# A change to a kernel

A Trainium2 kernel in Tile for eight cores. Each change is traced through the code before it is run; then its result is given, and at the end why.

## The reference

~~~python
import math
import jax, jax.numpy as jnp
from jax import lax
import numpy as np
D_MODEL = 1024
BATCH = 1
SEQ = 1024
DEPTH = 1
CHUNK = 64
Q_BLOCK = 128
EPS = 1e-6
D_MIX = D_MODEL
CONV_W = D_MIX // 4
CONV_K = 3
DIFF_HEADS = 4
DIFF_DH = D_MIX // 16
DIFF_DV = 2 * DIFF_DH
DIFF_W = DIFF_HEADS * DIFF_DV
GLA_HEADS = 4
GLA_DK = D_MIX // 16
GLA_DV = D_MIX // 16
GLA_W = GLA_HEADS * GLA_DV
GLA_RANK = 16
GLA_TAU = 16.0
D_FF = 4 * D_MODEL
SIZES = (CONV_W, CONV_W, CONV_W,
         DIFF_HEADS * 2 * DIFF_DH, DIFF_HEADS * 2 * DIFF_DH, DIFF_W,
         GLA_HEADS * GLA_DK, GLA_HEADS * GLA_DK, GLA_W, GLA_W, GLA_RANK)
D_IN = sum(SIZES)
SPLITS = tuple(int(s) for s in np.cumsum(SIZES)[:-1])
kernel_name = 'hybrid_conv_diffattn_gla_block'
def rms_norm(x, g):
    xf = x.astype(jnp.float32)
    y = xf * lax.rsqrt(jnp.mean(jnp.square(xf), axis=-1, keepdims=True) + EPS)
    return (y * g.astype(jnp.float32)).astype(x.dtype)
def short_conv(u, b_gate, c_gate, w):
    z = c_gate * u
    y = lax.conv_general_dilated(z, w.astype(z.dtype)[:, None, :], window_strides=(1,),
                                 padding=[(CONV_K - 1, 0)],
                                 dimension_numbers=('NWC', 'WIO', 'NWC'),
                                 feature_group_count=CONV_W)
    return b_gate * y
def diff_attention(q, k, v, q_g, k_g, lam, sub_g, lam_init):
    bsz, seq = q.shape[0], q.shape[1]
    q = rms_norm(q, q_g).astype(jnp.float32) * (DIFF_DH ** -0.5)
    k = rms_norm(k, k_g).astype(jnp.float32)
    v = v.astype(jnp.float32)
    nb = seq // Q_BLOCK
    qb = jnp.moveaxis(q.reshape(bsz, nb, Q_BLOCK, DIFF_HEADS, 2, DIFF_DH), 1, 0)
    pos = jnp.arange(seq)
    key_chunk = pos // CHUNK
    slopes = jnp.asarray([2.0 ** (-8.0 * (h + 1) / DIFF_HEADS) for h in range(DIFF_HEADS)],
                         dtype=jnp.float32)
    def block(args):
        q_blk, i = args
        tq = i * Q_BLOCK + jnp.arange(Q_BLOCK)
        dist = jnp.abs(tq[:, None] - pos[None, :]).astype(jnp.float32)
        visible = key_chunk[None, :] <= (tq // CHUNK)[:, None]
        bias = jnp.where(visible[None], -slopes[:, None, None] * dist[None], -jnp.inf)
        s = jnp.einsum('bqhcd,bkhcd->bchqk', q_blk, k) + bias
        p = jax.nn.softmax(s, axis=-1)
        a = p[:, 0] - lam * p[:, 1]
        return jnp.einsum('bhqk,bkhe->bqhe', a, v)
    o = lax.map(block, (qb, jnp.arange(nb)))
    o = jnp.moveaxis(o, 0, 1).reshape(bsz, seq, DIFF_HEADS, DIFF_DV)
    return rms_norm(o, sub_g) * (1.0 - lam_init)
def gla(q, k, v, g_out, a_lr, a_w, a_b, norm_g):
    bsz, seq = q.shape[0], q.shape[1]
    nc = seq // CHUNK
    shp_k = (bsz, nc, CHUNK, GLA_HEADS, GLA_DK)
    log_a = jax.nn.log_sigmoid((a_lr @ a_w + a_b).astype(jnp.float32)) / GLA_TAU
    b = jnp.cumsum(log_a.reshape(shp_k), axis=2)
    b_last = b[:, :, -1]
    qf = q.astype(jnp.float32).reshape(shp_k) * (GLA_DK ** -0.5)
    kf = k.astype(jnp.float32).reshape(shp_k)
    vf = v.astype(jnp.float32).reshape(bsz, nc, CHUNK, GLA_HEADS, GLA_DV)
    q_in = qf * jnp.exp(b)
    k_in = kf * jnp.exp(-b)
    k_end = kf * jnp.exp(b_last[:, :, None] - b)
    causal = jnp.tril(jnp.ones((CHUNK, CHUNK), dtype=bool))
    att = jnp.where(causal, jnp.einsum('bcthd,bcshd->bchts', q_in, k_in), 0.0)
    o_intra = jnp.einsum('bchts,bcshe->bcthe', att, vf)
    kv = jnp.einsum('bcshd,bcshe->bchde', k_end, vf)
    def step(state, inp):
        dec, kv_c = inp
        return dec[..., None] * state + kv_c, state
    s0 = jnp.zeros((bsz, GLA_HEADS, GLA_DK, GLA_DV), jnp.float32)
    _, s_prev = lax.scan(step, s0, (jnp.moveaxis(jnp.exp(b_last), 1, 0), jnp.moveaxis(kv, 1, 0)))
    o_inter = jnp.einsum('bcthd,bchde->bcthe', q_in, jnp.moveaxis(s_prev, 0, 1))
    o = (o_intra + o_inter).reshape(bsz, seq, GLA_HEADS, GLA_DV)
    o = rms_norm(o, norm_g).reshape(bsz, seq, GLA_W)
    return o * jax.nn.silu(g_out.astype(jnp.float32))
def setup_float32(seed: int = 0) -> dict:
    key = jax.random.key(0)
    ks = jax.random.split(key, 15)
    def nrm(k, shape, scale):
        return jax.random.normal(k, shape, jnp.float32) * scale
    return {
        'x': nrm(ks[0], (BATCH, SEQ, D_MODEL), 1.0),
        'ln1_g': 1.0 + nrm(ks[1], (DEPTH, D_MODEL), 0.02),
        'w_in': nrm(ks[2], (DEPTH, D_MODEL, D_IN), D_MODEL ** -0.5),
        'conv_w': nrm(ks[3], (DEPTH, CONV_K, CONV_W), CONV_K ** -0.5),
        'q_norm_g': 1.0 + nrm(ks[4], (DEPTH, DIFF_DH), 0.02),
        'k_norm_g': 1.0 + nrm(ks[5], (DEPTH, DIFF_DH), 0.02),
        'diff_lambda': nrm(ks[6], (DEPTH, 4, DIFF_DH), 0.1),
        'diff_subln_g': 1.0 + nrm(ks[7], (DEPTH, DIFF_DV), 0.02),
        'gla_alpha_w': nrm(ks[8], (DEPTH, GLA_RANK, GLA_HEADS * GLA_DK), GLA_RANK ** -0.5),
        'gla_alpha_b': nrm(ks[9], (DEPTH, GLA_HEADS * GLA_DK), 0.01),
        'gla_norm_g': 1.0 + nrm(ks[10], (DEPTH, GLA_DV), 0.02),
        'w_out': nrm(ks[11], (DEPTH, D_MIX, D_MODEL), D_MIX ** -0.5),
        'ln2_g': 1.0 + nrm(ks[12], (DEPTH, D_MODEL), 0.02),
        'w_mlp1': nrm(ks[13], (DEPTH, D_MODEL, D_FF), D_MODEL ** -0.5),
        'w_mlp2': nrm(ks[14], (DEPTH, D_FF, D_MODEL), D_FF ** -0.5),
    }
def reference_float32(x, ln1_g, w_in, conv_w, q_norm_g, k_norm_g, diff_lambda, diff_subln_g,
              gla_alpha_w, gla_alpha_b, gla_norm_g, w_out, ln2_g, w_mlp1, w_mlp2):
    bsz, seq = x.shape[0], x.shape[1]
    for l in range(DEPTH):
        h = rms_norm(x, ln1_g[l])
        z = h @ w_in[l]
        (u, c_b, c_c, d_q, d_k, d_v, g_q, g_k, g_v, g_g, g_a) = jnp.split(z, SPLITS, axis=-1)
        y_conv = short_conv(u, c_b, c_c, conv_w[l])
        lam_init = 0.8 - 0.6 * math.exp(-0.3 * l)
        lp = diff_lambda[l].astype(jnp.float32)
        lam = jnp.exp(jnp.sum(lp[0] * lp[1])) - jnp.exp(jnp.sum(lp[2] * lp[3])) + lam_init
        y_diff = diff_attention(d_q.reshape(bsz, seq, DIFF_HEADS, 2, DIFF_DH),
                                d_k.reshape(bsz, seq, DIFF_HEADS, 2, DIFF_DH),
                                d_v.reshape(bsz, seq, DIFF_HEADS, DIFF_DV),
                                q_norm_g[l], k_norm_g[l], lam, diff_subln_g[l], lam_init)
        y_gla = gla(g_q, g_k, g_v, g_g, g_a, gla_alpha_w[l], gla_alpha_b[l], gla_norm_g[l])
        y = jnp.concatenate([y_conv.astype(x.dtype),
                             y_diff.reshape(bsz, seq, DIFF_W).astype(x.dtype),
                             y_gla.astype(x.dtype)], axis=-1)
        x = x + y @ w_out[l]
        h2 = rms_norm(x, ln2_g[l])
        x = x + jnp.square(jax.nn.relu(h2 @ w_mlp1[l])) @ w_mlp2[l]
    return x
_drawn_inputs = setup_float32
def setup_float32(seed=0):
    import zlib
    import numpy as np
    out = dict(_drawn_inputs(seed))
    spreads = {}
    factors = {'q_norm_g': 7.083,
     'k_norm_g': 6.072,
     'diff_subln_g': 5.63,
     'gla_alpha_b': 8.0,
     'gla_norm_g': 8.0,
     'ln2_g': 3.605}
    for name, (base, spread) in spreads.items():
        noise = np.random.default_rng([zlib.crc32(name.encode()), seed]).standard_normal(out[name].shape)
        drawn = base * np.exp(spread * noise) if base else spread * noise
        out[name] = __import__('jax').numpy.asarray(drawn.astype(out[name].dtype))
    for name, factor in factors.items():
        out[name] = (out[name] * factor).astype(out[name].dtype)
    return out
def setup_inputs():
    return {k: jnp.asarray(v).astype(jnp.bfloat16) for k, v in setup_float32(0).items()}
def reference(**inputs):
    out = reference_float32(**{k: v.astype(jnp.float32) for k, v in inputs.items()})
    return jax.tree.map(lambda v: v.astype(jnp.bfloat16), out)
~~~

## The kernel

This version passes the check below. Parts that the changes do not touch are left out, as marked.

~~~python
import ml_dtypes
import numpy as np
import concourse.bass as bass
from concourse import mybir
BF = mybir.dt.bfloat16
F32 = mybir.dt.float32
F32R = mybir.dt.float32r
ACTF = mybir.ActivationFunctionType
ALU = mybir.AluOpType
# ... lines 10 to 15 stand in the diff
        "gla_alpha_w": (None, None, ("core_a", "core_b")),
        "gla_alpha_b": (None, ("core_a", "core_b")),
    }
# ... lines 19 to 28 stand in the diff
        slope = 2.0 ** (-2.0 * (c // 2 + 1))
        q, k = p[:, None], p[None, :]
        d = np.where(k > q, -2.0 * slope * (k - q), 0.0)
        d = np.where((k // 64) > (q // 64), -30000.0, d)
# ... lines 33 to 36 left out
def kernel(tc, ins, outs):
# ... lines 38 to 43 left out
    w_in = ins["w_in"][0].rearrange("(k p) f -> p k f", p=128)
    w_out = ins["w_out"][0].rearrange("(k p) f -> p k f", p=128)
    w1d = ins["w_mlp1"][0].rearrange("(k p) f -> p k f", p=128)
    w2d = ins["w_mlp2"][0].rearrange("(k p) f -> p k f", p=128)
    xr = x.rearrange("(t p) d -> p t d", p=128)
# ... lines 49 to 52 left out
    with sb_cm as sb, ov_cm as ov, psa_cm as psa, pss_cm as pss:
        def bank(shape, dt=F32):
            return psa.tile(shape, dt, tag="a", name="pa")
        def bank2(shape=(128, 1024), dt=F32):
            return pss.tile(list(shape), dt, tag="s", name="ps")
        wo = sb.tile([128, 8, 1024], BF, name="wo")
        w1 = sb.tile([128, 8, 4096], BF, name="w1")
# ... lines 60 to 107 stand in the diff
            xown = sb.tile([128, 1024], BF, name="xown")
            nc.sync.dma_start(out=lamb[:], in_=ins["diff_lambda"][0].rearrange("(o a) b -> o a b", o=1).to_broadcast([128, 4, 64]))
            nc.sync.dma_start(out=gd[:, 0:1], in_=ins["diff_subln_g"][0].rearrange("(p o) -> p o", o=1))
            nc.sync.dma_start(out=gd[0:64, 1:2], in_=ins["gla_norm_g"][0].rearrange("(p o) -> p o", o=1))
# ... lines 112 to 121 left out
            nc.vector.memset(onesb[:], 1.0)
            epst = sb.tile([128, 1], F32, name="epst")
# ... lines 124 to 135 stand in the diff
            vv = pa.tile([128, 8], F32, name="vv")
            lnv = pa.tile([128, 8], F32, name="lnv")
# ... lines 138 to 145 stand in the diff
            SA = sb.tile([128, 8, 96], BF, name="SA")
# ... lines 147 to 157 stand in the diff
            kin = pa.tile([64, 1024], BF, name="kin")
            kt = pa.tile([128, 8, 64], BF, name="kt")
            att = pa.tile([128, 8, 128], BF, name="att")
            sc0 = pa.tile([64, 32, 16], F32, name="sc0")
# ... lines 162 to 164 left out
            def gb(n, k0=0, k1=8):
                return g1[:, k0:k1].unsqueeze(2).to_broadcast([128, k1 - k0, n])
            T = {}
            def tr(i):
# ... lines 169 to 172 left out
                dst = xT[:, :, i * 128:(i + 1) * 128]
# ... lines 174 to 177 left out
            def stat(i):
                junk = wk.tile([128, 1024], BF, tag="junk", name="junk")
                nc.scalar.activation(out=junk[:], in_=X[i // 2][:, i % 2, :], func=ACTF.Square, accum_out=ss[:, i:i + 1])
            def rstd(n):
                s4 = slice(4 * n, 4 * n + 4)
                nc.vector.tensor_scalar(out=vv[:, s4], in0=ss[:, s4], scalar1=1.0 / 1024, scalar2=EPS, op0=ALU.mult, op1=ALU.add)
                nc.scalar.activation(out=lnv[:, s4], in_=vv[:, s4], func=ACTF.Ln)
# ... lines 185 to 191 stand in the diff
            def qk_mm(n):
                ps = bank([128, 512])
                T["qk", n] = ps
# ... lines 195 to 210 left out
            def qk_out(n):
                ps, rs = T["qk", n], T["rs"]
                nc.vector.scalar_tensor_tensor(out=kaug[0:64, half(n)], in0=ps[64:128, :], scalar=gqk[64:128, 0:1],
                                               in1=rs[64:128, :], op0=ALU.mult, op1=ALU.mult)
                nc.vector.tensor_tensor(out=qaug[0:64, half(n)], in0=ps[0:64, :], in1=rs[0:64, :], op=ALU.mult)
            def rbc(n):
# ... lines 217 to 249 stand in the diff
                pos = 0
                while pos < i * 128:
                    w = min(512, i * 128 - pos)
                    nc.tensor.matmul(S[:, pos:pos + w], lhsT=qs, rhs=kaug[:, pos:pos + w], start=True, stop=True)
# ... lines 254 to 259 left out
            def maxrow(n):
                mr = bank([1, 512])
                for a in range(4):
# ... lines 263 to 269 stand in the diff
                q1 = (n + 1) * 512
                S = bank2()
# ... lines 272 to 289 left out
            def pv(i):
                n = i // 4
                O = bank([128, 129])
                for j in range(i + 1):
                    P, off, qlo = PT[(n, j)]
                    a = off + i * 128 - qlo
                    nc.tensor.matmul(O[:], lhsT=P[:, a:a + 128], rhs=V[:, j, 1:130], start=(j == 0), stop=(j == i))
                rl = wk.tile([128, 1], F32, tag="rl", bufs=2, name="rl")
                nc.vector.reciprocal(out=rl[:], in_=O[:, 0:1])
                nc.vector.tensor_scalar(out=SD[:, i, :], in0=O[:, 1:129], scalar1=rl[:, 0:1], scalar2=None, op0=ALU.mult)
# ... lines 300 to 306 stand in the diff
                nc.scalar.activation(out=e1[:], in_=alf, func=ACTF.Abs)
                nc.vector.tensor_scalar(out=mn[:], in0=alf, scalar1=0.0, scalar2=None, op0=ALU.min)
                nc.scalar.activation(out=e1[:], in_=e1[:], func=ACTF.Exp, scale=-1.0)
                nc.scalar.activation(out=e1[:], in_=e1[:], func=ACTF.Ln, bias=1.0)
                T["e1"], T["mn"] = e1, mn
            def alpha_out():
                nc.vector.tensor_tensor(out=la[:].rearrange("p a b -> p (a b)"), in0=T["mn"][:], in1=T["e1"][:], op=ALU.subtract)
            def cums():
                bT = bank2()
# ... lines 316 to 327 stand in the diff
                for i in range(8):
                    nc.tensor.matmul(ap_[:, i * 128:(i + 1) * 128], lhsT=kin[:, i * 128:(i + 1) * 128],
                                     rhs=qin[:, i * 128:(i + 1) * 128], start=True, stop=True)
# ... lines 331 to 343 left out
            def gout():
                og = bank([128, 8, 32])
                for i in range(8):
                    nc.tensor.matmul(og[:, i, :], lhsT=att[:, i, :], rhs=V[:, i, 130:162], start=True, stop=False)
                    for c in range(2):
                        nc.tensor.matmul(og[64 * c:64 * c + 64, i, :], lhsT=qin[:, i * 128 + 64 * c:i * 128 + 64 * c + 64],
                                         rhs=Sb[:, 2 * i + c, :], start=False, stop=True)
# ... lines 351 to 359 stand in the diff
                ge = wk.tile([128, 8, 32], F32, tag="ge", name="ge")
                nc.gpsimd.tensor_scalar(out=gc[:], in0=V[:, :, 162:194], scalar1=-80.0, scalar2=None, op0=ALU.max)
                nc.scalar.activation(out=ge[:], in_=gc[:], func=ACTF.Exp, scale=-1.0)
# ... lines 363 to 377 stand in the diff
                nc.vector.memset(epst[:], EPS)
# ... lines 379 to 392 stand in the diff
                tr(1)
                nc.vector.tensor_tensor(out=wt[:], in0=wqk[:], in1=gb(128), op=ALU.mult)
                nc.vector.tensor_copy(out=wqh[:], in_=wt[:])
                tr(2)
                nc.vector.tensor_tensor(out=wql[:], in0=wt[:], in1=wqh[:], op=ALU.subtract)
# ... lines 398 to 489 stand in the diff
            nc.vector.tensor_reduce(out=lsum[:], in_=lpr[:], axis=AX.X, op=ALU.add)
            lex = pb.tile([128, 2], F32, name="lex")
            nc.scalar.activation(out=lex[:], in_=lsum[:], func=ACTF.Exp)
            nlam = pb.tile([128, 1], F32, name="nlam")
            nc.vector.scalar_tensor_tensor(out=nlam[:], in0=lex[:, 1:2], scalar=-0.2, in1=lex[:, 0:1], op0=ALU.add, op1=ALU.subtract)
            gdf = pb.tile([128, 2], F32, name="gdf")
            nc.vector.tensor_scalar(out=gdf[:, 0:1], in0=gd[:, 0:1], scalar1=0.8, scalar2=None, op0=ALU.mult)
            nc.vector.tensor_copy(out=gdf[:, 1:2], in_=gd[:, 1:2])
            yT = pb.tile([128, 8, 128], BF, name="yT")
# ... lines 499 to 541 stand in the diff
                    nc.tensor.matmul(wp[:, ns], lhsT=yT[:, k, :], rhs=wo[:, k, ns], start=False, stop=(k == 5))
                nc.vector.tensor_tensor(out=x1b[:, ns], in0=wp[:, ns], in1=xown[:, ns], op=ALU.add)
            hT = pb.tile([128, 8, 128], BF, name="hT")
# ... lines 545 to 552 left out
            ss2 = pb.tile([128, 1], F32, name="ss2")
            junk2 = wk.tile([128, 1024], BF, tag="junk", name="junk")
            nc.scalar.activation(out=junk2[:], in_=x1[:], func=ACTF.Square, accum_out=ss2[:])
# ... lines 556 to 562 stand in the diff
                    ff = f * 8 + j
                    for k in range(8):
                        nc.tensor.matmul(mp[:, j * 128:(j + 1) * 128], lhsT=w1[:, k, ff * 128:(ff + 1) * 128],
                                         rhs=hT[:, k, :], start=(k == 0), stop=(k == 7))
# ... lines 567 to 582 stand in the diff
~~~

## The check

Each version is built for the chip and then run in the instruction-level simulator with its race detector on. The run must end, and the outputs must be finite and agree with the reference within bounds. A version can fail by a data race, a semaphore race, a deadlock, NaN or inf, wrong values, a read of memory that it has not written, or a refusal by the build. The simulator fills memory that was never written with NaN and refuses most reads of bytes that still belong to an earlier tile. Tile gives a tile its slot at its first write; tiles of one tag take their slots in the order in which the code first writes them, while other ready work may be reordered; a deadlock over slots is found when the kernel is built.

## Change 1, to the kernel above

~~~diff
--- before.py
+++ after.py
@@ -10,6 +10,7 @@
 AX = mybir.AxisListType
 GROUP = [list(range(8))]
 EPS = 1e-6
+PIECES = ((0, 256), (256, 256), (512, 384), (896, 128))
 def input_shard_spec():
     return {
         "conv_w": (None, None, ("core_a", "core_b", "hbm")),
@@ -19,10 +20,11 @@
 def _tables():
     p = np.arange(128)
     same = (p[:, None] // 64) == (p[None, :] // 64)
-    ident = np.eye(128)
+    ext = np.zeros((128, 258))
+    ext[p, p + 2] = 1.0
     tri = (same & (p[:, None] <= p[None, :])).astype(np.float64)
     blk = same.astype(np.float64) / 64.0
-    common = np.concatenate([ident, tri, blk], axis=1).astype(np.float32)
+    common = np.concatenate([ext, tri, blk], axis=1).astype(np.float32)
     dmat = np.zeros((8, 128, 256), np.float32)
     krow = np.zeros((8, 1024), np.float32)
     for c in range(8):
@@ -60,48 +62,49 @@
         pa_cm = tc.sbuf_pool(name="pa", bufs=1)
         wk_cm = tc.sbuf_pool(name="wk", bufs=1)
         with pa_cm as pa, wk_cm as wk:
-            nc.scalar.add_instruction(mybir.InstLoadActFuncSet(name=nc.get_next_instruction_name(), ins=[], outs=[], act_func_set_id=6))
-            common = sb.tile([128, 384], BF, name="common")
+            X = [ov.tile([128, 2, 1024], BF, name=f"X{c}", offset=4096 * c) for c in range(4)]
+            for a in range(2):
+                nc.sync.dma_start(out=X[0][:, a, :], in_=xr[:, a, :])
+            common = sb.tile([128, 514], BF, name="common")
             nc.scalar.dma_start(out=common[:], in_=common_d[:, :])
-            ident, tri, blk = common[:, 0:128], common[:, 128:256], common[:, 256:384]
-            X = [ov.tile([128, 2, 1024], BF, name=f"X{c}", offset=4096 * c) for c in range(4)]
-            for c in range(4):
-                (nc.sync if c % 2 else nc.scalar).dma_start(out=X[c][:], in_=xr[:, 2 * c:2 * c + 2, :])
-            g1 = pa.tile([128, 8], BF, name="g1")
-            nc.scalar.dma_start(out=g1[:], in_=ins["ln1_g"][0].rearrange("(k p) -> p k", p=128))
+            ident, tri, blk = common[:, 2:130], common[:, 258:386], common[:, 386:514]
             pid_sp = nc.sync.partition_id()
             hoff = (pid_sp // 2)
             wqk = ov.tile([128, 8, 128], BF, name="wqk", offset=32768)
             wg = ov.tile([128, 8, 128], BF, name="wg", offset=34816)
-            wuc = ov.tile([128, 8, 80], BF, name="wuc", offset=40448)
-            wn = ov.tile([128, 8, 224], BF, name="wn", offset=36864)
+            wn = ov.tile([128, 8, 304], BF, name="wn", offset=36864)
             dm = pa.tile([128, 256], BF, name="dm")
             nc.sync.dma_start(out=wqk[:, :, 0:64], in_=w_in[:, :, bass.ds(768 + pid_sp * 64, 64)])
             nc.sync.dma_start(out=wqk[:, :, 64:128], in_=w_in[:, :, bass.ds(1280 + pid_sp * 64, 64)])
-            nc.sync.dma_start(out=wuc[:, :, 64:80], in_=w_in[:, :, 3328:3344])
-            nc.sync.dma_start(out=wuc[:, :, 0:32], in_=w_in[:, :, bass.ds(pid_sp * 32, 32)])
-            nc.sync.dma_start(out=wuc[:, :, 32:64], in_=w_in[:, :, bass.ds(512 + pid_sp * 32, 32)])
+            g1 = pa.tile([128, 8], BF, name="g1")
+            nc.scalar.dma_start(out=g1[:], in_=ins["ln1_g"][0].rearrange("(k p) -> p k", p=128))
+            for c in range(1, 4):
+                nc.scalar.dma_start(out=X[c][:], in_=xr[:, 2 * c:2 * c + 2, :])
+            nc.scalar.add_instruction(mybir.InstLoadActFuncSet(name=nc.get_next_instruction_name(), ins=[], outs=[], act_func_set_id=6))
+            nc.sync.dma_start(out=wn[:, :, 0:128], in_=w_in[:, :, bass.ds(1792 + hoff * 128, 128)])
+            nc.sync.dma_start(out=wn[:, :, 128:160], in_=w_in[:, :, bass.ds(2816 + pid_sp * 32, 32)])
+            nc.sync.dma_start(out=wn[:, :, 160:192], in_=w_in[:, :, bass.ds(3072 + pid_sp * 32, 32)])
+            nc.sync.dma_start(out=wn[:, :, 192:224], in_=w_in[:, :, bass.ds(256 + pid_sp * 32, 32)])
+            nc.sync.dma_start(out=wn[:, :, 224:256], in_=w_in[:, :, bass.ds(pid_sp * 32, 32)])
+            nc.sync.dma_start(out=wn[:, :, 256:288], in_=w_in[:, :, bass.ds(512 + pid_sp * 32, 32)])
+            nc.sync.dma_start(out=wn[:, :, 288:304], in_=w_in[:, :, 3328:3344])
             qaug = pa.tile([128, 1024], F32R, name="qaug")
             kaug = pa.tile([128, 1024], F32R, name="kaug")
             nc.vector.memset(kaug[64:128, :].bitcast(F32), 0.0)
             nc.vector.memset(kaug[96:97, :].bitcast(F32), 1.0)
+            nc.sync.dma_start(out=wg[:, :, 0:64], in_=w_in[:, :, bass.ds(2304 + hoff * 64, 64)])
+            nc.sync.dma_start(out=wg[:, :, 64:128], in_=w_in[:, :, bass.ds(2560 + hoff * 64, 64)])
             nc.sync.dma_start(out=dm[:], in_=dmat_d[bass.ds(pid_sp, 1), :, :].rearrange("o p f -> (o p) f"))
             nc.sync.dma_start(out=kaug[64:65, :].bitcast(F32), in_=krow_d[bass.ds(pid_sp, 1), :])
-            nc.sync.dma_start(out=wg[:, :, 0:64], in_=w_in[:, :, bass.ds(2304 + hoff * 64, 64)])
-            nc.sync.dma_start(out=wg[:, :, 64:128], in_=w_in[:, :, bass.ds(2560 + hoff * 64, 64)])
-            nc.sync.dma_start(out=wn[:, :, 0:128], in_=w_in[:, :, bass.ds(1792 + hoff * 128, 128)])
-            nc.sync.dma_start(out=wn[:, :, 128:160], in_=w_in[:, :, bass.ds(2816 + pid_sp * 32, 32)])
-            nc.sync.dma_start(out=wn[:, :, 160:192], in_=w_in[:, :, bass.ds(3072 + pid_sp * 32, 32)])
-            nc.sync.dma_start(out=wn[:, :, 192:224], in_=w_in[:, :, bass.ds(256 + pid_sp * 32, 32)])
             qg = pa.tile([128, 2], BF, name="qg")
             nc.gpsimd.dma_start(out=qg[64:128, 0:1], in_=ins["q_norm_g"][0].rearrange("(p o) -> p o", o=1))
             nc.gpsimd.dma_start(out=qg[64:128, 1:2], in_=ins["k_norm_g"][0].rearrange("(p o) -> p o", o=1))
-            aw = pa.tile([128, 64], BF, name="aw")
-            nc.gpsimd.memset(aw[64:96, :], 0.0)
-            nc.gpsimd.dma_start(out=aw[64:80, :], in_=ins["gla_alpha_w"][0])
-            nc.gpsimd.dma_start(out=aw[80:81, :], in_=ins["gla_alpha_b"][0:1, :])
-            cw = pa.tile([32, 3], BF, name="cw")
-            nc.gpsimd.dma_start(out=cw[:], in_=ins["conv_w"][0].rearrange("k c -> c k"))
+            aw = pa.tile([32, 64], BF, name="aw")
+            nc.gpsimd.memset(aw[:], 0.0)
+            nc.gpsimd.dma_start(out=aw[0:16, :], in_=ins["gla_alpha_w"][0])
+            nc.gpsimd.dma_start(out=aw[16:17, :], in_=ins["gla_alpha_b"][0:1, :])
+            cwb = pa.tile([128, 3, 32], BF, name="cwb")
+            nc.gpsimd.dma_start(out=cwb[:], in_=ins["conv_w"][0:1, :, :].to_broadcast([128, 3, 32]))
             lamb = sb.tile([128, 4, 64], BF, name="lamb")
             gd = sb.tile([128, 3], BF, name="gd")
             g2 = sb.tile([128, 8], BF, name="g2")
@@ -124,12 +127,12 @@
             epsb = pa.tile([128, 128], BF, name="epsb")
             gqk = pa.tile([128, 1], F32, name="gqk")
             sgn = pa.tile([128, 1], F32, name="sgn")
+            g1f = pa.tile([128, 8], F32, name="g1f")
             wt = pa.tile([128, 8, 128], F32, tag="wt", name="wt")
             wqh = pa.tile([128, 8, 128], BF, name="wqh")
             wql = pa.tile([128, 8, 128], BF, name="wql")
             wgs = pa.tile([128, 8, 128], BF, name="wgs")
-            wus = pa.tile([128, 8, 80], BF, name="wus")
-            wns = pa.tile([128, 8, 224], BF, name="wns")
+            wns = pa.tile([128, 8, 304], BF, name="wns")
             xT = ov.tile([128, 8, 1024], BF, name="xT", offset=16384)
             ss = pa.tile([128, 8], F32, name="ss")
             rr = pa.tile([128, 8], F32, name="rr")
@@ -138,8 +141,7 @@
             diagr = pa.tile([128, 8, 128], BF, name="diagr")
             diagv = pa.tile([128, 8, 128], BF, name="diagv")
             R = pa.tile([128, 1024], BF, name="R")
-            R2 = pa.tile([32, 1024], F32, name="R2")
-            V = pa.tile([128, 8, 226], BF, name="V")
+            V = pa.tile([128, 8, 306], BF, name="V")
             negm = pa.tile([128, 8], F32, name="negm")
             nmh = pa.tile([128, 8], BF, name="nmh")
             nml = pa.tile([128, 8], BF, name="nml")
@@ -147,11 +149,11 @@
             SD = sb.tile([128, 8, 128], BF, name="SD")
             RA = sb.tile([128, 8, 96], BF, name="RA")
             RD = sb.tile([128, 8, 128], BF, name="RD")
-            U = pa.tile([64, 512], F32, name="U")
-            Z = pa.tile([32, 1026], BF, name="Z")
-            aT = pa.tile([128, 1024], BF, name="aT")
-            wd = pa.tile([32, 3, 32], BF, name="wd")
-            cwf = pa.tile([32, 3], F32, name="cwf")
+            z = pa.tile([128, 8, 32], BF, name="z")
+            zk = pa.tile([128, 8, 3, 32], BF, name="zk")
+            EBR = pa.tile([128, 1024], BF, name="EBR")
+            ebias = pa.tile([128, 1], F32, name="ebias")
+            aT = pa.tile([32, 1024], BF, name="aT")
             la = pa.tile([128, 8, 64], BF, name="la")
             EB = pa.tile([128, 1024], F32, tag="wt", name="EB")
             qin = pa.tile([64, 1024], BF, name="qin")
@@ -185,7 +187,7 @@
                 nc.scalar.activation(out=rr[:, s4], in_=lnv[:, s4], func=ACTF.Exp, scale=-0.5)
                 nc.vector.tensor_tensor(out=diagv[:, s4, :], in0=ident.unsqueeze(1).to_broadcast([128, 4, 128]),
                                         in1=vv[:, s4].unsqueeze(2).to_broadcast([128, 4, 128]), op=ALU.mult)
-                nc.vector.tensor_tensor(out=diagr[:, s4, :], in0=ident.unsqueeze(1).to_broadcast([128, 4, 128]),
+                nc.gpsimd.tensor_tensor(out=diagr[:, s4, :], in0=ident.unsqueeze(1).to_broadcast([128, 4, 128]),
                                         in1=rr[:, s4].unsqueeze(2).to_broadcast([128, 4, 128]), op=ALU.mult)
             def half(n):
                 return slice(n * 512, n * 512 + 512)
@@ -217,33 +219,27 @@
                 rp = bank([128, 512])
                 nc.tensor.matmul(rp[:], lhsT=onesb[:, 0:128], rhs=diagr[:, 4 * n:4 * n + 4, :], start=True, stop=True)
                 nc.scalar.copy(out=R[:, half(n)], in_=rp[:])
-                nc.scalar.activation(out=R2[:, half(n)], in_=rp[0:32, :], func=ACTF.Square)
-            def uc_mm(n):
-                up = bank([128, 512])
-                for k in range(8):
-                    nc.tensor.matmul(up[0:80, :], lhsT=wus[:, k, :], rhs=xT[:, k, half(n)], start=(k == 0), stop=(k == 7))
-                T["up", n] = up
-            def uc_out(n):
-                up = T["up", n]
-                nc.vector.tensor_tensor(out=aT[64:80, half(n)], in0=up[64:80, :], in1=R[64:80, half(n)], op=ALU.mult)
-                nc.vector.tensor_tensor(out=U[32:64, :], in0=up[0:32, :], in1=R2[:, half(n)], op=ALU.mult)
-                nc.vector.tensor_tensor(out=Z[:, 2 + n * 512:514 + n * 512], in0=up[32:64, :], in1=U[32:64, :], op=ALU.mult)
             def g_mm(n):
                 gp = bank([128, 512])
                 for k in range(8):
                     nc.tensor.matmul(gp[:], lhsT=wgs[:, k, :], rhs=xT[:, k, half(n)], start=(k == 0), stop=(k == 7))
-                zg = wk.tile([128, 512], F32, tag="zg", bufs=2, name="zg")
-                nc.vector.tensor_tensor(out=zg[:], in0=gp[:], in1=R[:, half(n)], op=ALU.mult)
-                T["zg", n] = zg
-            def g_out(n):
-                zg = T["zg", n]
-                nc.vector.scalar_tensor_tensor(out=qin[:, half(n)], in0=zg[0:64, :], scalar=0.125, in1=EB[0:64, half(n)], op0=ALU.mult, op1=ALU.mult)
-                nc.vector.tensor_tensor(out=kin[:, half(n)], in0=zg[64:128, :], in1=EB[64:128, half(n)], op=ALU.mult)
+                nc.vector.tensor_tensor(out=kin[:, half(n)], in0=gp[64:128, :], in1=EBR[64:128, half(n)], op=ALU.mult)
+                nc.vector.tensor_tensor(out=qin[:, half(n)], in0=gp[0:64, :], in1=EBR[0:64, half(n)], op=ALU.mult)
             def v_mm(i):
-                vp = bank([128, 224])
+                vp = bank([128, 304])
                 for k in range(8):
                     nc.tensor.matmul(vp[:], lhsT=xT[:, k, i * 128:(i + 1) * 128], rhs=wns[:, k, :], start=(k == 0), stop=(k == 7))
-                nc.scalar.activation(out=V[:, i, 2:226], in_=vp[:], func=ACTF.Copy, scale=rr[:, i:i + 1])
+                nc.scalar.activation(out=V[:, i, 2:306], in_=vp[:], func=ACTF.Copy, scale=rr[:, i:i + 1])
+            def conv_z(n):
+                s4 = slice(4 * n, 4 * n + 4)
+                nc.gpsimd.tensor_tensor(out=z[:, s4, :], in0=V[:, s4, 226:258], in1=V[:, s4, 258:290], op=ALU.mult)
+                nc.gpsimd.tensor_tensor(out=zk[:, s4, :, :], in0=z[:, s4, :].unsqueeze(2).to_broadcast([128, 4, 3, 32]),
+                                        in1=cwb[:].unsqueeze(1).to_broadcast([128, 4, 3, 32]), op=ALU.mult)
+            def a_tr():
+                ap2 = bank([16, 8, 128], BF)
+                for i in range(8):
+                    nc.tensor.transpose(ap2[:, i, :], V[:, i, 290:306], ident)
+                nc.vector.tensor_copy(out=aT[0:16, :], in_=ap2[:].rearrange("p a b -> p (a b)"))
             def p1(i):
                 S = bank2()
                 qs = qaug[:, i * 128:(i + 1) * 128]
@@ -263,7 +259,7 @@
                     i = 4 * n + a
                     nc.tensor.matmul(mr[:, a * 128:(a + 1) * 128], lhsT=nmh[:, i:i + 1], rhs=ident, start=True, stop=False)
                     nc.tensor.matmul(mr[:, a * 128:(a + 1) * 128], lhsT=nml[:, i:i + 1], rhs=ident, start=False, stop=True)
-                nc.vector.tensor_copy(out=qaug[96:97, half(n)], in_=mr[:])
+                nc.scalar.copy(out=qaug[96:97, half(n)], in_=mr[:])
             PT = {}
             POFF = {(1, 0): 32768, (1, 2): 34816, (1, 4): 36864, (0, 0): 38656, (0, 2): 40448, (1, 6): 41728}
             def p2(n, ja):
@@ -300,7 +296,7 @@
             def alpha():
                 al = bank([128, 8, 64])
                 for i in range(8):
-                    nc.tensor.matmul(al[:, i, :], lhsT=aT[64:96, i * 128:(i + 1) * 128], rhs=aw[64:96, :], start=True, stop=True)
+                    nc.tensor.matmul(al[:, i, :], lhsT=aT[:, i * 128:(i + 1) * 128], rhs=aw[:], start=True, stop=True)
                 e1 = wk.tile([128, 512], F32, tag="lnm", name="e1")
                 mn = wk.tile([128, 512], F32, tag="rs", name="mn")
                 alf = al[:].rearrange("p a b -> p (a b)")
@@ -316,12 +312,15 @@
                 for i in range(8):
                     for d in range(2):
                         nc.tensor.matmul(bT[64 * d:64 * d + 64, i * 128:(i + 1) * 128], lhsT=la[:, i, :], rhs=tri, start=True, stop=True)
-                nc.scalar.activation(out=EB[:], in_=bT[:], func=ACTF.Exp, scale=sgn[:, 0:1])
-                nc.gpsimd.tensor_copy(out=sc0[:, :, 1:16], in_=EB[0:64, 63:960:64].unsqueeze(1).to_broadcast([64, 32, 15]))
+                nc.scalar.activation(out=EB[:], in_=bT[:], func=ACTF.Exp, scale=sgn[:, 0:1], bias=ebias[:, 0:1])
+                for n in range(2):
+                    (nc.gpsimd if n else nc.vector).tensor_tensor(out=EBR[:, half(n)], in0=EB[:, half(n)], in1=R[:, half(n)], op=ALU.mult)
+                nc.gpsimd.tensor_scalar(out=sc0[:, :, 1:16], in0=EB[0:64, 63:960:64].unsqueeze(1).to_broadcast([64, 32, 15]),
+                                        scalar1=8.0, scalar2=None, op0=ALU.mult)
             def ktr():
                 kt_p = bank([128, 8, 64], BF)
                 for i in range(8):
-                    nc.tensor.transpose(kt_p[:, i, :], kin[:, i * 128:(i + 1) * 128], common[0:64, 0:64])
+                    nc.tensor.transpose(kt_p[:, i, :], kin[:, i * 128:(i + 1) * 128], common[0:64, 2:66])
                 nc.vector.tensor_copy(out=kt[:], in_=kt_p[:])
             def gatt():
                 ap_ = bank2()
@@ -351,9 +350,10 @@
                 nc.vector.tensor_copy(out=SA[:, :, 0:32], in_=og[:])
             def conv():
                 cp = bank([128, 8, 32])
-                for i in range(8):
-                    for k in range(3):
-                        nc.tensor.matmul(cp[:, i, :], lhsT=Z[:, i * 128 + k:i * 128 + k + 128], rhs=wd[:, k, :], start=(k == 0), stop=(k == 2))
+                for k in (2, 1, 0):
+                    nc.tensor.matmul(cp[:], lhsT=common[:, k:k + 128], rhs=zk[:, :, k, :], start=(k == 2), stop=False)
+                for k in (1, 0):
+                    nc.tensor.matmul(cp[:, 1:8, :], lhsT=common[:, k + 128:k + 256], rhs=zk[:, 0:7, k, :], start=False, stop=(k == 0))
                 nc.vector.tensor_tensor(out=SA[:, :, 64:96], in0=cp[:], in1=V[:, :, 194:226], op=ALU.mult)
             def silu():
                 gc = wk.tile([128, 8, 32], F32, tag="gc", name="gc")
@@ -363,15 +363,11 @@
                 nc.scalar.activation(out=ge[:], in_=ge[:], func=ACTF.Ln, bias=1.0)
                 nc.scalar.activation(out=ge[:], in_=ge[:], func=ACTF.Exp, scale=-1.0)
                 nc.gpsimd.tensor_tensor(out=SA[:, :, 32:64], in0=ge[:], in1=V[:, :, 162:194], op=ALU.mult)
-            def send(dst, src):
-                with tc.collective(replica_groups=GROUP, shared_outs=[dst[:]], sems=1) as cc:
-                    (recv,) = cc.sems
-                    inc = cc.remote_dma_broadcast_einops(dst[:], src[:], remote_sem=recv, rearrange="R p S f -> S p R f")
-                    cc.wait_inc(recv, inc, acquire=[dst[:]])
             ET = mybir.EngineType
-            with tc.manual_schedule(engines={ET.PE, ET.DVE, ET.Activation}):
+            MAN = {ET.PE, ET.DVE, ET.Activation}
+            with tc.manual_schedule(engines=MAN):
                 wb_ = bank([128, 512])
-                for _ in range(10):
+                for _ in range(7):
                     nc.tensor.matmul(wb_[:], lhsT=onesb[:, 0:128], rhs=onesb[:], start=True, stop=True)
                 nc.vector.memset(qaug[64:128, :].bitcast(F32), 0.0)
                 nc.vector.memset(qaug[64:65, :].bitcast(F32), 1.0)
@@ -379,14 +375,14 @@
                 nc.vector.memset(epsb[:], EPS)
                 nc.vector.memset(sgn[0:64, :], 1.0 / 16.0)
                 nc.vector.memset(sgn[64:128, :], -1.0 / 16.0)
+                nc.vector.memset(ebias[0:64, :], -2.0794415416798357)
+                nc.vector.memset(ebias[64:128, :], 0.0)
                 nc.gpsimd.memset(V[:, :, 1:2], 1.0)
-                nc.gpsimd.memset(Z[:, 0:2], 0.0)
-                nc.gpsimd.memset(aT[64:96, :], 1.0)
+                nc.gpsimd.memset(aT[:], 1.0)
                 nc.gpsimd.memset(sc0[:, :, 0:1], 0.0)
                 nc.gpsimd.memset(sc1[:, :, 0:1], 0.0)
-                nc.gpsimd.tensor_tensor(out=wus[:], in0=wuc[:], in1=gb(80), op=ALU.mult)
+                nc.gpsimd.tensor_tensor(out=wns[:, 0:4, :], in0=wn[:, 0:4, :], in1=gb(304, 0, 4), op=ALU.mult)
                 nc.gpsimd.tensor_tensor(out=wgs[:], in0=wg[:], in1=gb(128), op=ALU.mult)
-                nc.gpsimd.tensor_tensor(out=wns[:], in0=wn[:], in1=gb(224), op=ALU.mult)
                 tr(0)
                 stat(0)
                 stat(1)
@@ -398,92 +394,92 @@
                 tr(3)
                 stat(2)
                 stat(3)
-                nc.vector.scalar_tensor_tensor(out=gqk[64:128, :], in0=qg[64:128, 0:1], scalar=0.125,
-                                               in1=qg[64:128, 1:2], op0=ALU.mult, op1=ALU.mult)
-                nc.vector.tensor_copy(out=cwf[:], in_=cw[:])
-                for k in range(3):
-                    nc.gpsimd.tensor_scalar(out=wd[:, k, :], in0=common[0:32, 0:32], scalar1=cwf[:, k:k + 1], scalar2=None, op0=ALU.mult)
+                rstd(0)
                 tr(4)
                 tr(5)
                 qk_mm(0)
-                rstd(0)
+                stat(4)
+                stat(5)
+                nc.vector.tensor_copy(out=g1f[:], in_=g1[:])
+                for k in range(4, 8):
+                    nc.scalar.activation(out=wns[:, k, :], in_=wn[:, k, :], func=ACTF.Copy, scale=g1f[:, k:k + 1])
                 qk_sq(0)
                 tr(6)
                 tr(7)
-                stat(4)
-                stat(5)
-                uc_mm(0)
+                nc.vector.scalar_tensor_tensor(out=gqk[64:128, :], in0=qg[64:128, 0:1], scalar=0.125,
+                                               in1=qg[64:128, 1:2], op0=ALU.mult, op1=ALU.mult)
+                v_mm(0)
                 qk_ms(0)
-                rbc(0)
                 stat(6)
                 stat(7)
                 qk_out(0)
+                v_mm(1)
+                rstd(1)
+                v_mm(2)
+                v_mm(3)
+                conv_z(0)
                 qk_mm(1)
-                rstd(1)
                 qk_sq(1)
-                uc_out(0)
-                uc_mm(1)
                 p1(0)
                 p1(1)
+                v_mm(4)
                 qk_ms(1)
+                v_mm(5)
+                p1(2)
+                v_mm(6)
+                qk_out(1)
+                p1(3)
+                v_mm(7)
+                conv_z(1)
+                rbc(0)
                 rbc(1)
-                p1(2)
-                p1(3)
-                qk_out(1)
-                uc_out(1)
+                maxrow(0)
+                p1(4)
+                a_tr()
+                p2(0, 0)
+                alpha()
+                p2(0, 2)
+                alpha_out()
+                p1(5)
+                cums()
+                p1(6)
                 g_mm(0)
-                maxrow(0)
-                alpha()
+                p1(7)
                 g_mm(1)
-                alpha_out()
-                p2(0, 0)
-                p2(0, 2)
-                v_mm(0)
-                p1(4)
-                v_mm(1)
-                cums()
-                p1(5)
-                v_mm(2)
-                p1(6)
-                g_out(0)
-                v_mm(3)
-                p1(7)
-                g_out(1)
-                v_mm(4)
+                conv()
                 ktr()
-                v_mm(5)
                 maxrow(1)
                 gatt()
-                v_mm(6)
-                v_mm(7)
                 p2(1, 0)
                 gstate()
                 p2(1, 2)
-                conv()
+                pv(0)
+                pv(1)
+                silu()
                 p2(1, 4)
-                for i in range(2):
-                    pv(i)
-                p2(1, 6)
-                silu()
+                pv(2)
                 gout()
-                for i in range(2, 4):
-                    pv(i)
-            send(RA, SA)
-            with tc.manual_schedule(engines={ET.PE, ET.DVE, ET.Activation}):
-                for i in range(4, 8):
-                    pv(i)
-            send(RD, SD)
-        w2 = [ov.tile([128, 32, 256], BF, name=f"w2{q}", offset=16384 * q) for q in range(2)]
-        for q in range(2):
-            nc.sync.dma_start(out=w2[q][:], in_=w2d[:, :, q * 256:(q + 1) * 256])
+            with tc.collective(replica_groups=GROUP, shared_outs=[RA[:], RD[:]], sems=2) as cc:
+                ra_sem, rd_sem = cc.sems
+                inc_a = cc.remote_dma_broadcast_einops(RA[:], SA[:], remote_sem=ra_sem, rearrange="R p S f -> S p R f")
+                with tc.manual_schedule(engines=MAN):
+                    p2(1, 6)
+                    for i in range(3, 8):
+                        pv(i)
+                inc_d = cc.remote_dma_broadcast_einops(RD[:], SD[:], remote_sem=rd_sem, rearrange="R p S f -> S p R f")
+                cc.wait_inc(ra_sem, inc_a, acquire=[RA[:]])
+                cc.wait_inc(rd_sem, inc_d, acquire=[RD[:]])
         pb_cm = tc.sbuf_pool(name="pb", bufs=1, reuse_waits="tile")
         wb_cm = tc.sbuf_pool(name="wb", bufs=1, reuse_waits="tile")
         with pb_cm as pb, wb_cm as wk:
-            w2.append(pb.tile([128, 32, 384], BF, name="w22"))
-            w2.append(pb.tile([128, 32, 128], BF, name="w23"))
-            for q, (c0, cw_) in ((2, (512, 384)), (3, (896, 128))):
-                nc.vector.tensor_copy(out=w2[q][0:1, 0, 0:1], in_=RD[0:1, 0, 0:1])
-                nc.sync.dma_start(out=w2[q][:], in_=w2d[:, :, c0:c0 + cw_])
+            w2 = [ov.tile([128, 32, 256], BF, name=f"w2{q}", offset=16384 * q) for q in range(2)]
+            w2.append(pb.tile([128, 32, 512], BF, name="w22"))
+            nc.sync.dma_start(out=w2[0][:], in_=w2d[:, :, 0:256])
+            nc.vector.tensor_copy(out=w2[1][0:1, 0, 0:1], in_=RD[0:1, 0, 0:1])
+            nc.vector.tensor_copy(out=w2[2][0:1, 0:32:16, 0:1], in_=RD[0:1, 0:2, 0:1])
+            nc.sync.dma_start(out=w2[1][:], in_=w2d[:, :, 256:512])
+            for a in range(2):
+                nc.sync.dma_start(out=w2[2][:, 16 * a:16 * a + 16, :], in_=w2d[:, 16 * a:16 * a + 16, 512:1024])
             lpr = pb.tile([128, 2, 64], F32, name="lpr")
             nc.gpsimd.tensor_tensor(out=lpr[:], in0=lamb[:, 0:4:2, :], in1=lamb[:, 1:4:2, :], op=ALU.mult)
             lsum = pb.tile([128, 2], F32, name="lsum")
@@ -499,43 +495,46 @@
             Y = pb.tile([128, 1024], BF, name="Y")
             ms12 = pb.tile([128, 8], F32, name="ms12")
             rst = pb.tile([128, 8], F32, name="rst")
-            nc.gpsimd.tensor_copy(out=Y[:, 0:256].rearrange("p (s c) -> p s c", s=8), in_=RA[:, :, 64:96])
+            x1b = pb.tile([128, 1024], BF, name="x1b")
+            x1 = pb.tile([128, 1024], F32, name="x1")
+            wp = bank2()
             sqg = wk.tile([128, 8, 32], F32, tag="sqg", name="sqg")
-            nc.gpsimd.tensor_tensor(out=sqg[:], in0=RA[:, :, 0:32], in1=RA[:, :, 0:32], op=ALU.mult)
+            nc.vector.tensor_tensor(out=sqg[:], in0=RA[:, :, 0:32], in1=RA[:, :, 0:32], op=ALU.mult)
+            nc.scalar.copy(out=Y[:, 0:256].rearrange("p (s c) -> p s c", s=8), in_=RA[:, :, 64:96])
             nc.vector.tensor_reduce(out=ms12[:, 4:8], in_=sqg[:].rearrange("p (h c) e -> p h (c e)", c=2), axis=AX.X, op=ALU.add)
             nc.scalar.activation(out=rst[:, 4:8], in_=ms12[:, 4:8], func=ACTF.Ln, scale=1.0 / 64, bias=epst[:, 0:1])
             nc.scalar.activation(out=rst[:, 4:8], in_=rst[:, 4:8], func=ACTF.Exp, scale=-0.5)
             yg = wk.tile([128, 8, 32], F32, tag="yg", name="yg")
-            nc.gpsimd.tensor_tensor(out=yg[:], in0=RA[:, :, 0:32], in1=RA[:, :, 32:64], op=ALU.mult)
-            nc.gpsimd.tensor_tensor(out=Y[:, 768:1024].rearrange("p (h e) -> p h e", h=4),
+            nc.vector.tensor_tensor(out=yg[:], in0=RA[:, :, 0:32], in1=RA[:, :, 32:64], op=ALU.mult)
+            nc.vector.tensor_tensor(out=Y[:, 768:1024].rearrange("p (h e) -> p h e", h=4),
                                     in0=yg[:].rearrange("p (h c) e -> p h (c e)", c=2),
                                     in1=rst[:, 4:8].unsqueeze(2).to_broadcast([128, 4, 64]), op=ALU.mult)
-            D = wk.tile([128, 4, 128], F32, tag="D", name="D")
-            nc.vector.scalar_tensor_tensor(out=D[:], in0=RD[:, 1:8:2, :], scalar=nlam[:, 0:1], in1=RD[:, 0:8:2, :],
-                                           op0=ALU.mult, op1=ALU.add)
-            dsq = wk.tile([128, 128], F32, tag="dsq", name="dsq")
-            for h in range(4):
-                nc.scalar.activation(out=dsq[:], in_=D[:, h, :], func=ACTF.Square, accum_out=ms12[:, h:h + 1])
-            nc.scalar.activation(out=rst[:, 0:4], in_=ms12[:, 0:4], func=ACTF.Ln, scale=1.0 / 128, bias=epst[:, 0:1])
-            nc.scalar.activation(out=rst[:, 0:4], in_=rst[:, 0:4], func=ACTF.Exp, scale=-0.5)
-            nc.vector.tensor_tensor(out=Y[:, 256:768].rearrange("p (h e) -> p h e", h=4), in0=D[:],
-                                    in1=rst[:, 0:4].unsqueeze(2).to_broadcast([128, 4, 128]), op=ALU.mult)
             yp = bank([128, 4, 128], BF)
             for a, k in enumerate((0, 1, 6, 7)):
                 nc.tensor.transpose(yp[:, a, :], Y[:, k * 128:(k + 1) * 128], ident)
-            nc.vector.tensor_copy(out=yT[:, 0:2, :], in_=yp[:, 0:2, :])
+            nc.scalar.copy(out=yT[:, 0:2, :], in_=yp[:, 0:2, :])
             nc.vector.tensor_scalar(out=yT[:, 6:8, :], in0=yp[:, 2:4, :], scalar1=gdf[:, 1:2], scalar2=None, op0=ALU.mult)
-            yp2 = bank([128, 4, 128], BF)
-            for a in range(4):
-                nc.tensor.transpose(yp2[:, a, :], Y[:, (2 + a) * 128:(3 + a) * 128], ident)
-            nc.vector.tensor_scalar(out=yT[:, 2:6, :], in0=yp2[:], scalar1=gdf[:, 0:1], scalar2=None, op0=ALU.mult)
-            x1b = pb.tile([128, 1024], BF, name="x1b")
-            x1 = pb.tile([128, 1024], F32, name="x1")
-            wp = bank2()
             for n in range(2):
                 ns = slice(n * 512, n * 512 + 512)
                 for a, k in enumerate((0, 1, 6, 7)):
                     nc.tensor.matmul(wp[:, ns], lhsT=yT[:, k, :], rhs=wo[:, k, ns], start=(a == 0), stop=False)
+            D = wk.tile([128, 4, 128], F32, tag="D", name="D")
+            dsq = wk.tile([128, 128], F32, tag="dsq", name="dsq")
+            yps = []
+            for t in range(2):
+                h2 = slice(2 * t, 2 * t + 2)
+                nc.vector.scalar_tensor_tensor(out=D[:, h2, :], in0=RD[:, 4 * t + 1:4 * t + 4:2, :], scalar=nlam[:, 0:1],
+                                               in1=RD[:, 4 * t:4 * t + 4:2, :], op0=ALU.mult, op1=ALU.add)
+                for h in (2 * t, 2 * t + 1):
+                    nc.scalar.activation(out=dsq[:], in_=D[:, h, :], func=ACTF.Square, accum_out=ms12[:, h:h + 1])
+                nc.scalar.activation(out=rst[:, h2], in_=ms12[:, h2], func=ACTF.Ln, scale=1.0 / 128, bias=epst[:, 0:1])
+                nc.scalar.activation(out=rst[:, h2], in_=rst[:, h2], func=ACTF.Exp, scale=-0.5)
+                nc.vector.tensor_tensor(out=Y[:, 256 + 256 * t:512 + 256 * t].rearrange("p (h e) -> p h e", h=2), in0=D[:, h2, :],
+                                        in1=rst[:, h2].unsqueeze(2).to_broadcast([128, 2, 128]), op=ALU.mult)
+                yp2 = bank([128, 2, 128], BF)
+                for a in range(2):
+                    nc.tensor.transpose(yp2[:, a, :], Y[:, (2 + 2 * t + a) * 128:(3 + 2 * t + a) * 128], ident)
+                nc.vector.tensor_scalar(out=yT[:, 2 + 2 * t:4 + 2 * t, :], in0=yp2[:], scalar1=gdf[:, 0:1], scalar2=None, op0=ALU.mult)
             for n in range(2):
                 ns = slice(n * 512, n * 512 + 512)
                 for k in (2, 3, 4, 5):
@@ -556,7 +555,7 @@
             r2q = pb.tile([128, 1], F32, name="r2q")
             nc.vector.tensor_scalar(out=ss2[:], in0=ss2[:], scalar1=1.0 / 1024, scalar2=EPS, op0=ALU.mult, op1=ALU.add)
             nc.vector.reciprocal(out=r2q[:], in_=ss2[:])
-            aF = pb.tile([128, 32, 128], BF, name="aF")
+            aF = ov.tile([128, 32, 128], BF, name="aF", offset=32768)
             for f in range(4):
                 mp = bank2()
                 for j in range(8):
@@ -567,16 +566,16 @@
                 ar = wk.tile([128, 1024], BF, tag="ar", name="ar")
                 nc.scalar.activation(out=ar[:], in_=mp[:], func=ACTF.Relu)
                 nc.vector.tensor_tensor(out=aF[:, f * 8:f * 8 + 8, :].rearrange("p a b -> p (a b)"), in0=ar[:], in1=ar[:], op=ALU.mult)
-            for q, (c0, cw_) in enumerate(((0, 256), (256, 256), (512, 384), (896, 128))):
-                qs = slice(c0, c0 + cw_)
-                op_ = bank([128, cw_])
-                for ff in range(32):
-                    nc.tensor.matmul(op_[:], lhsT=aF[:, ff, :], rhs=w2[q][:, ff, :], start=(ff == 0), stop=(ff == 31))
-                mine = pb.tile([128, cw_], BF, tag="mine", bufs=2, name="mine")
-                nc.vector.scalar_tensor_tensor(out=mine[:], in0=op_[:], scalar=r2q[:, 0:1], in1=x1[:, qs], op0=ALU.mult, op1=ALU.add)
-                ev = pb.tile([128, 8, cw_], BF, tag="ev", bufs=2, name="ev")
-                with tc.collective(replica_groups=GROUP, shared_outs=[ev[:]], sems=1) as cc:
-                    (recv,) = cc.sems
-                    inc = cc.remote_dma_broadcast_einops(ev[:], mine[:], remote_sem=recv, repeat="R p f -> S p R f")
-                    cc.wait_inc(recv, inc, acquire=[ev[:]])
-                nc.sync.dma_start(out=outs[0][0].rearrange("(s p) d -> p s d", p=128)[:, :, qs], in_=ev[:])
+            ev = [pb.tile([128, 8, w], BF, name=f"ev{c0}") for c0, w in PIECES]
+            with tc.collective(replica_groups=GROUP, shared_outs=[e[:] for e in ev], sems=len(PIECES), stream="out") as cc:
+                for q, (c0, cw_) in enumerate(PIECES):
+                    qs = slice(c0, c0 + cw_)
+                    op_ = bank([128, cw_])
+                    wq, wc = (w2[q], 0) if q < 2 else (w2[2], c0 - 512)
+                    for ff in range(32):
+                        nc.tensor.matmul(op_[:], lhsT=aF[:, ff, :], rhs=wq[:, ff, wc:wc + cw_], start=(ff == 0), stop=(ff == 31))
+                    mine = pb.tile([128, cw_], BF, name=f"mine{q}")
+                    nc.vector.scalar_tensor_tensor(out=mine[:], in0=op_[:], scalar=r2q[:, 0:1], in1=x1[:, qs], op0=ALU.mult, op1=ALU.add)
+                    inc = cc.remote_dma_broadcast_einops(ev[q][:], mine[:], remote_sem=cc.sems[q], repeat="R p f -> S p R f")
+                    cc.wait_inc(cc.sems[q], inc, acquire=[ev[q][:]])
+                    nc.sync.dma_start(out=outs[0][0].rearrange("(s p) d -> p s d", p=128)[:, :, qs], in_=ev[q][:])
~~~

### Trace

1. The diff, hunk by hunk.
- `PIECES` gives four output column pieces. `common` grows from 384 to 514 columns, with a 258-column shifted identity.
- Loads: `X[0]` goes in two sync DMAs, the activation-table load moves, `wuc` merges into `wn` (304 columns), `aw` becomes [32,64], and `cwb` replaces `cw`.
- Tiles: `wus`, `R2`, `U`, `Z`, `wd`, `cwf` go; `g1f`, `z`, `zk`, `EBR`, `ebias` come; `V` is 306 wide, `aT` [32,1024].
- Helpers: `diagr` moves to gpsimd; `uc_*` and `g_out` go; `conv_z` and `a_tr` come; `g_mm` uses `EBR`; `maxrow` copies on ScalarE; `cums` has a bias; `conv` uses five matmuls.
- Schedule reordered, and one collective carries both `RA` and `RD`.
- Tail: `w2` split anew, the D part in halves, `aF` in `ov` at 32768, one collective for four `ev` tiles.

2. Columns of `wn` and `V`. `v_mm` writes `V[:, i, 2:306]` from 304 columns. `wn` 0:128 lands at V 2:130, 128:160 at 130:162, 160:192 at 162:194, 192:224 (the b gate, source 256) at 194:226, 224:256 (u, source 0) at 226:258, 256:288 (c gate, source 512) at 258:290, 288:304 (source 3328:3344) at 290:306. `SIZES` puts the low-rank input at 3328, so every printed reader matches: `pv` 1:130, `gout` 130:162, `silu` 162:194, `conv` 194:226, `conv_z` and `a_tr` the rest.

3. Scaled weights. Rows 0 to 3 of `wns` come from gpsimd with `gb(304, 0, 4)`, a [128,4,304] broadcast. Rows 4 to 7 come from `nc.scalar.activation(... scale=g1f[:, k:k + 1])`, and `g1f` is copied just before. All eight precede `v_mm(0)`. `rr` for tiles 0 to 3 comes from `rstd(0)`, after `stat(3)`; `rstd(1)`, after `stat(7)`, precedes `v_mm(4)`. No unwritten read.

4. Overlays in `ov`. `wn` holds 8·304·2 = 4864 bytes, 36864 to 41728, the old end of `wuc`. `P` for (0,0) starts at 38656 and (1,6) at 41728. Could `p2(0, 0)` overwrite `wn` before its readers end? Both readers feed `wns`, consumed by `v_mm(7)`, traced before `p2(0, 0)`, and Tile tracks the overlap. `aF` covers 32768 to 40960, over `P` tiles last read by `pv(7)`; its first write comes after `RD` has arrived. `w2[0]` and `w2[1]` end at 32768, so they do not meet it.

5. Convolution arithmetic. `ext[p, p + 2] = 1`, so `common[:, k:k + 128]` maps row p to m = p + 2 − k, i.e. out[m] takes z[m − 2 + k] times tap k, the causal filter. For the carry, `common[:, k + 128:k + 256]` has a one where p = m + k + 126: k=1 gives m=0 from 127; k=0 gives m=0 from 126 and m=1 from 127. The last column is 255 for k=0 and 256 for k=1, inside 258, so `tri` is not touched. Blocks 1 to 7 take zk blocks 0 to 6, and block 0 takes zero history.

6. The `cp` group. The k=2 matmul has `start=True` over all 256 columns of one bank, so all bits are set; the other four add. Is block 0 left without a `stop`? Yes: `stop=(k == 0)` sits only on `cp[:, 1:8, :]`. The Trainium skill's PSUM page says the last flag behaves as the plain flag and has no observed effect, so the sums are complete. Whether a builder check objects is not visible.

7. `zk`. `z` is unsqueezed to [128,4,3,32] and `cwb` likewise; three free dims, gpsimd, SBUF only. `cwb` is filled by a broadcast load of a [1,3,32] shard. `conv_z(0)` follows `v_mm(3)` and `conv_z(1)` follows `v_mm(7)`. Every element read in `conv` is written.

8. Alpha. `a_tr` transposes [128,16] slices to a [16,8,128] bf16 tile, 2048 bytes, one bank. It copies rows 0:16 over `aT`, preset to 1.0. `aw` is zeroed, rows 0:16 weights and row 16 bias, so rows 17 to 31 contribute 1·0. K=32 at partition 0 on both operands. Values and bias hold.

9. Gate scaling. `ebias` is −ln 8 on rows 0:64, so `EB` there is exp(b)/8, replacing the old 0.125 on q; rows 64:128 keep exp(−b). `sc0` multiplies by 8.0, recovering the decay. Does another reader of `EB` now see the eighth? The unchanged body of `gstate` is left out, so this is not closed by a printed line; every printed reader is adjusted. `R` is written by both `rbc` calls before `cums`, and `EBR` is full before each `g_mm`. One more bf16 rounding is small.

10. PSUM slots under manual order. `qk_mm(0)` is held across `tr(6)`, `tr(7)`, `v_mm(0)` and `qk_ms(0)`; before, `uc_mm(0)`'s bank was live in that span as well. `qk_mm(1)` is held across `v_mm(4)`, `qk_ms(1)`, `v_mm(5)`, `v_mm(6)`, and each `v_mm` bank is evacuated at once. Slots come from a free pool, so the held one need not be reused in turn. Live `a` tiles do not grow, and no circular wait is found.
`e1` and `mn` now stay live across `p2(0, 0)` and `p2(0, 2)`. The printed part of `p2` names neither tag; the rest is left out.

11. Attention order. `p1(2)` and `p1(3)` need keys below 512, given by `qk_out(0)`. `p1(4)` follows `qk_out(1)`. `maxrow(0)` follows `p1(3)`, `maxrow(1)` follows `p1(7)`. ScalarE reads `mr` from PSUM and writes an F32R row at partition 96, which it may do. `pv(3)` uses only n=0 tiles; `pv(6)` and `pv(7)` come after `p2(1, 6)`.

12. First collective. Before `inc_a`, `SA` has columns 0:32 from `gout`, 32:64 from `silu`, 64:96 from `conv`. `SD` is complete after `pv(7)`, before `inc_d`. Separate semaphores `ra_sem` and `rd_sem` mean no increment of one can meet the wait of the other. Both waits come after both sends, so every core sends before it waits.

13. Tail. The seed of `w2[2]` touches rows 0 and 16, one in each later DMA half, with [1,2,1] on both sides. The D halves read RD heads 1,3/0,2 and 5,7/4,6; Y blocks are 2,3 then 4,5; `yT` 2:4 then 4:6. `wp` starts each bank once and stops at k=5. Interleaved transposes use other banks.

14. Output. q=2 reads `w2[2]` columns 0:384, q=3 reads 384:512. Each `ev` and `mine` has its own tile and semaphore. In `pb`, `aF` gives back 8192 bytes; `ev` goes from 2·6144 to 16384 and `mine` from 1536 to 2048, so the pool shrinks by 3584. In phase 1 the removed `R2`, `U`, `Z` and `zg` outweigh the new tiles.

15. Weighing. No printed line yields a certain fault. The remaining risks are an unseen reader of `EB` in `gstate` (wrong values), the missing `stop` on block 0, and the manual schedule nested in a collective. The riskiest new access is the carry matmul onto `cp[:, 1:8, :]`, closed by the full-width k=2 start. The forecast is a pass.

Verdict before the run: it passes the check (chance of passing: 78 in 100).

### Result

The version passed the check.

## Why change 1 passed

A near version gave wrong values:

~~~text
AssertionError: relative error 3.644020e-01 > 2e-2
assert 0.3644020016860964 < 0.02
~~~

From that version to this one:

~~~diff
--- before.py
+++ after.py
@@ -321,5 +321,5 @@
                 kt_p = bank([128, 8, 64], BF)
                 for i in range(8):
-                    nc.tensor.transpose(kt_p[:, i, :], kin[:, i * 128:(i + 1) * 128], common[0:64, 0:64])
+                    nc.tensor.transpose(kt_p[:, i, :], kin[:, i * 128:(i + 1) * 128], common[0:64, 2:66])
                 nc.vector.tensor_copy(out=kt[:], in_=kt_p[:])
             def gatt():
~~~

The place that could most easily have broken is a direct slice of `common` in `ktr`. `_tables` no longer begins with a plain identity: `ext` is 258 columns wide and `ext[p, p + 2] = 1.0`, so that `conv` can read shifted windows of it. The identity proper starts at column 2.

The alias follows the shift, `ident ... = common[:, 2:130]`, but `ktr` does not use the alias; it slices the table itself. The passing version reads `common[0:64, 2:66]`, where row p has its one at column p, a true 64 by 64 identity.

The near version still had `common[0:64, 0:64]`. The rule is the skill's for the PE transpose: `out = in.T @ identity`. With that slice, output column m takes `kin` row m − 2: columns 0 and 1 of every `kt` block become 0, and rows 62 and 63 are dropped. The build, the race detector and the NaN fill have nothing to object to, since the other slice changes no shape and no order of instructions, and every byte is written and finite.

The run shows it: `relative error 3.644020e-01 > 2e-2`, and only this operand differs. That the error travels through the state built from `kt` is likely; that consumer's body is not printed.

On a chip. No chip run of this version is shown, and a pass in the simulator leaves that open.

The trace in hindsight. The forecast was right, but its reasons miss the place that mattered. Step 5 derived `ext[p, p + 2] = 1` and tested it on `conv` only; the `ktr` operand, the one other slice of `common` printed outside the alias line, is never examined. Step 15 names the carry matmul as riskiest; the near run shows the transpose operand was the live danger.

One sentence of step 10 is false: it has `e1` and `mn` live across `p2(0, 0)` and `p2(0, 2)`. In the new order `alpha()` comes after `p2(0, 0)` and `alpha_out()` after `p2(0, 2)`, so they stay live across `p2(0, 2)` only; the slip overstates a risk and does not touch the verdict. 

Step 9 leaves a `gstate` reader of `EB` open, and step 6 a builder objection to the absent `stop` on block 0; the pass settles both for this checker. Step 10 rested on a guess about slot reuse and on the unprinted body of `p2`; the build finding no deadlock settles the outcome, not the guess.

To carry over. When a change shifts or pads a constant table, list every slice of that table, including those that bypass its alias, and recompute what each selects; a shifted identity in a transpose gives finite wrong values and no other message.
